# A change to a kernel

A Trainium2 kernel in Tile for eight cores. Each change is traced through the code before it is run; then its result is given, and at the end why.

## The inputs

From the reference program:

~~~python
D_MODEL = 1024
BATCH = 1
SEQ = 512
DEPTH = 2
GRID_W = 64
CTX_LEN = 256
E_CONV = 768
CONV_WIDTH = 31
E_FOURIER = 512
FOURIER_GROUPS = 4
E_REC = 768
REC_HEADS = 6
REC_KEY = E_REC // REC_HEADS
REC_VAL = E_REC // REC_HEADS
CHUNK = 32
N_BRANCH = 3
EPS = 1e-6
K_MAX = 1.0 - 1e-6
_SPLIT_SIZES = (E_CONV, E_CONV, E_CONV,
                E_FOURIER, E_FOURIER,
                E_REC, E_REC, E_REC, E_REC, E_REC,
                N_BRANCH * D_MODEL)
D_IN = 3 * E_CONV + 2 * E_FOURIER + 5 * E_REC + N_BRANCH * D_MODEL
kernel_name = "hybrid_conv_fourier_hgrn2_dit_block"
_drawn_inputs = setup_float32
def setup_float32(seed: int = 0) -> dict:
    key = jax.random.key(0)
    ks = jax.random.split(key, 24)
    def nrm(k, shape, scale):
        return jax.random.normal(k, shape, jnp.float32) * scale
    return {
        "x": nrm(ks[0], (BATCH, SEQ, D_MODEL), 1.0),
        "c": nrm(ks[1], (BATCH, D_MODEL), 1.0),
        "ctx": nrm(ks[2], (BATCH, CTX_LEN, D_MODEL), 1.0),
        "c_ctx": nrm(ks[3], (D_MODEL,), 1.0),
        "w_ada": nrm(ks[4], (DEPTH, D_MODEL, 3 * D_MODEL), 0.5 * D_MODEL ** -0.5),
        "b_ada": nrm(ks[5], (DEPTH, 3 * D_MODEL), 0.02),
        "norm_g": 1.0 + nrm(ks[6], (DEPTH, D_MODEL), 0.02),
        "w_in": nrm(ks[7], (DEPTH, D_MODEL, D_IN), D_MODEL ** -0.5),
        "conv_w": nrm(ks[8], (DEPTH, CONV_WIDTH, 1, E_CONV), CONV_WIDTH ** -0.5),
        "conv_b": nrm(ks[9], (DEPTH, E_CONV), 0.02),
        "conv_ln_g": 1.0 + nrm(ks[10], (DEPTH, E_CONV), 0.02),
        "conv_ln_b": nrm(ks[11], (DEPTH, E_CONV), 0.02),
        "rec_lb": nrm(ks[12], (2, DEPTH, E_REC), 0.5),
        "rec_norm_g": 1.0 + nrm(ks[13], (DEPTH, E_REC), 0.02),
        "w_pa": nrm(ks[14], (DEPTH, E_CONV, D_MODEL), E_CONV ** -0.5),
        "w_pb": nrm(ks[15], (DEPTH, E_FOURIER, D_MODEL), E_FOURIER ** -0.5),
        "w_pc": nrm(ks[16], (DEPTH, E_REC, D_MODEL), E_REC ** -0.5),
        "w_out": nrm(ks[17], (DEPTH, D_MODEL, D_MODEL), D_MODEL ** -0.5),
        "final_g": 1.0 + nrm(ks[18], (D_MODEL,), 0.02),
    }
def setup_float32(seed=0):
    import zlib
    import numpy as np
    out = dict(_drawn_inputs(seed))
    spreads = {}
    factors = {'ctx': 8.0,
     'c_ctx': 8.0,
     'b_ada': 3.797,
     'norm_g': 7.487,
     'conv_b': 8.0,
     'conv_ln_g': 21.452,
     'conv_ln_b': 23.277,
     'rec_lb': 2.737,
     'rec_norm_g': 8.0,
     'final_g': 8.497}
    for name, (base, spread) in spreads.items():
        noise = np.random.default_rng([zlib.crc32(name.encode()), seed]).standard_normal(out[name].shape)
        drawn = base * np.exp(spread * noise) if base else spread * noise
        out[name] = __import__('jax').numpy.asarray(drawn.astype(out[name].dtype))
    for name, factor in factors.items():
        out[name] = (out[name] * factor).astype(out[name].dtype)
    return out
def setup_inputs():
    return {k: jnp.asarray(v).astype(jnp.bfloat16) for k, v in setup_float32(0).items()}
~~~

## The kernel

This version passes the check below. Parts that the changes do not touch are left out, as marked.

~~~python
import math
import ml_dtypes
import numpy as np
import concourse.bass as bass
from concourse import mybir
FP = mybir.dt.float32
BF = mybir.dt.bfloat16
U16 = mybir.dt.uint16
AF = mybir.ActivationFunctionType
OP = mybir.AluOpType
GROUPS = [list(range(8))]
EPS = 1e-6
LN_FMIN = float(math.log(1.0 - float(np.float32(1.0 - 1e-6))))
NEG_LN_KMAX = float(-math.log(float(np.float32(1.0 - 1e-6))))
A_VAL, A_GATE, A_Z, B_U, B_Z, Q_, FF, FB, I_, C_Z, GATES = (
    0, 768, 1536, 2304, 2816, 3328, 4096, 4864, 5632, 6400, 7168)
def input_shard_spec():
    all8 = ("core_a", "core_b", "hbm")
    return {
        "w_ada": (None, None, all8),
        "b_ada": (None, all8),
        "conv_w": (None, None, None, all8),
        "conv_b": (None, all8),
    }
def _tables():
    bf = ml_dtypes.bfloat16
    quarter = 256
# ... lines 28 to 32 left out
    emb = np.concatenate([
        np.broadcast_to(emb_r[:, None, :], (8, 64, 512)),
        np.broadcast_to(emb_c[None], (8, 64, 512))], -1).reshape(512, 1024).astype(np.float32)
    def dft(n):
        k = np.arange(n)
        ang = 2.0 * np.pi * ((k[:, None] * k[None, :]) % n) / n
        return np.cos(ang) / np.sqrt(n), np.sin(ang) / np.sqrt(n)
# ... lines 40 to 48 left out
    same = (s // 32) == (t // 32)
# ... lines 50 to 53 left out
    mm = np.stack([cf & ~rf, cf & rf, cb & ~rb, cb & rb]).astype(np.uint16)
# ... lines 55 to 57 left out
def kernel(tc, ins, outs):
    nc = tc.nc
    V, S, G, T = nc.vector, nc.scalar, nc.gpsimd, nc.tensor
# ... lines 61 to 66 left out
    with ExitStack() as es:
        cp = es.enter_context(tc.sbuf_pool(name="cp", bufs=1))
        wp = es.enter_context(tc.sbuf_pool(name="wp", bufs=1))
        s0p = tc.sbuf_pool(name="s0p", bufs=1)
        su = s0p.__enter__()
        ps = es.enter_context(tc.psum_pool(name="ps", bufs=1))
        def P_mm(dt=FP):
            return ps.tile([128, 1024 if dt == FP else 2048], dt, tag="mm", bufs=2, name="mm")
        def P_rc(dt=FP):
            return ps.tile([128, 1024 if dt == FP else 2048], dt, tag="rc", bufs=2, name="rc")
        def gather(dst, src, nm, pat, ns=5000):
            with tc.collective(replica_groups=GROUPS, shared_outs=[dst], sems=1, stream=nm) as cc:
                (recv,) = cc.sems
                inc = cc.remote_dma_broadcast_einops(dst, src, remote_sem=recv, repeat=pat)
                cc.wait_inc(recv, inc, acquire=[dst], expected_ns=ns)
        xo = su.tile([96, 1024], BF, tag="xo", name="xo")
        nc.sync.dma_start(out=xo[0:64, :], in_=ins["x"][0][bass.ds(pid * 64, 64), :])
        nc.sync.dma_start(out=xo[64:96, :], in_=ins["ctx"][0][bass.ds(pid * 32, 32), :])
        ident = cp.tile([128, 128], BF, name="ident")
        nc.scalar.dma_start(out=ident[:], in_=tab["ident"][:, :])
        cin = su.tile([16, 128], BF, name="cin")
        nc.scalar.dma_start(out=cin[0:8, :], in_=ins["c"][0, :].rearrange("(a p) -> a p", p=128))
        nc.scalar.dma_start(out=cin[8:16, :], in_=ins["c_ctx"][:].rearrange("(a p) -> a p", p=128))
        wada = [su.tile([128, 8, 384], BF, name="wada0", tag="wada0"),
                wp.tile([128, 8, 384], BF, name="wada1", tag="w_pc")]
        embo = su.tile([128, 8, 64], FP, tag="embo", name="embo")
        nc.sync.dma_start(out=embo[:], in_=tab["embT"][bass.ds(pid, 1), :, :].rearrange("o p (k t) -> (o p) k t", t=64))
        nc.sync.dma_start(out=wada[0][:], in_=ins["w_ada"][0].rearrange("(k p) n -> p k n", p=128))
        prmA = su.tile([32, 128], BF, name="prmA")
# ... lines 96 to 98 left out
        ones_m = cp.tile([128, 128], BF, name="ones_m")
        V.memset(ones_m[:], 1.0 / 1024.0)
        eps_t = cp.tile([128, 1], FP, name="eps_t")
# ... lines 102 to 104 left out
        cT = su.tile([128, 16], FP, name="cT")
        V.tensor_copy(cT[:], c_p[:, 0:16])
        cth = su.tile([128, 16], FP, name="cth")
        last_tanh = S.activation(cth[:], cT[:], AF.Tanh, scale=0.5)
        cs2 = su.tile([128, 16], FP, name="cs2")
        V.scalar_tensor_tensor(cs2[:], cth[:], 1.0, cT[:], OP.add, OP.mult)
        csl = cp.tile([128, 8, 2], BF, name="csl")
# ... lines 112 to 114 left out
        prA = cp.tile([128, 32], FP, name="prA")
        V.tensor_copy(prA[:], prA_p[:, 0:32])
        modT = [cp.tile([128, 8, 6], FP, name=f"modT{l}") for l in range(2)]
        def do_mod(l):
            mp = P_rc()
            for o in range(3):
                for k in range(8):
                    T.matmul(mp[:, 2 * o:2 * o + 2], lhsT=wada[l][:, k, 128 * o:128 * o + 128], rhs=csl[:, k, :],
                             start=(k == 0), stop=(k == 7), skip_group_check=True)
            ms_ = cp.tile([128, 6], FP, name=f"modsh{l}")
            V.tensor_tensor(ms_[:].rearrange("p (o v) -> p o v", v=2), mp[:, 0:6].rearrange("p (o v) -> p o v", v=2),
                            prA[:, 3 * l:3 * l + 3].unsqueeze(2).to_broadcast([128, 3, 2]), OP.add)
            gather(modT[l][:], ms_[:], f"mod{l}", "R p f -> S p R f")
        def mod_vecs(l):
            mv = modT[l][:].rearrange("p r (o v) -> p (r o) v", v=2)
            g = cp.tile([128, 8, 2], FP, name=f"g{l}")
            V.scalar_tensor_tensor(g[:], mv[:, 8:16, :], 1.0,
                                   prA[:, 6 + 8 * l:14 + 8 * l].unsqueeze(2).to_broadcast([128, 8, 2]), OP.add, OP.mult)
            return g, mv[:, 0:8, :], mv[:, 16:24, :]
# ... lines 134 to 137 left out
        xT = cp.tile([128, 8, 96], FP, name="xT")
        S.copy(xT[:, :, 64:96], xpv[:, :, 64:96])
        V.tensor_tensor(xT[:, :, 0:64], xpv[:, :, 0:64], embo[:], OP.add)
        hT = [cp.tile([128, 8, 2, 96], BF, name=f"hT{i}") for i in range(4)]
        msx_last = [None]
        def mean_square(sqs):
            mp = P_rc()
            for i, (t, n) in enumerate(sqs):
                for j in range(n):
                    m_ = T.matmul(mp[:, 0:96], lhsT=ones_m[:], rhs=t[:, j, :], start=(i == 0 and j == 0),
                             stop=(i == len(sqs) - 1 and j == n - 1))
            msx_last[0] = getattr(m_, "ins", m_)
            return mp
        sq0 = su.tile([128, 8, 96], BF, tag="sq0", name="sq0")
# ... lines 152 to 155 left out
        rs0 = su.tile([128, 96], FP, name="rs0")
# ... lines 157 to 160 left out
        xn0 = [su.tile([128, 2, 96], BF, name=f"xn0{i}") for i in range(4)]
# ... lines 162 to 165 left out
        MT = [("ff", [(FF + head * 128, 128)]), ("fb", [(FB + head * 128, 128)]), ("q", [(Q_ + head * 128, 128)]),
# ... lines 167 to 171 left out
        def load_win(l, res, sel_, after=None):
            d_ = None
            for nm, parts in MT[sel_]:
                t = wp.tile([128, 8, 128], BF, tag="wi", bufs=6, name=f"wi_{nm}{l}")
                if after is not None:
                    V.tensor_copy(t[0:1, 0, 0:1], after)
                    after = None
                o = 0
                for off, wd in parts:
                    d_ = nc.sync.dma_start(out=t[:, :, o:o + wd],
                                           in_=w_in[l][:, bass.ds(off, wd)].rearrange("(k p) n -> p k n", p=128))
                    o += wd
                res[nm] = t[:, :, 0:o]
            return d_
        win = {}
        load_win(0, win, slice(0, 2))
        prm = su.tile([128, 128], BF, name="prm")
        V.memset(prm[:], 0.0)
        nc.sync.dma_start(out=prm[0:62, 0:96], in_=ins["conv_w"][:, :, 0, :].rearrange("l w c -> (l w) c"))
        nc.sync.dma_start(out=prm[62:64, 0:96], in_=ins["conv_b"][:, :])
        for l in range(2):
            for g in range(3):
                nc.sync.dma_start(out=prm[31 * l + 8 * g:31 * l + 8 * g + 7, 96:128], in_=ins["conv_w"][l, 24:31, 0, 32 * g:32 * g + 32])
        nc.sync.dma_start(out=prm[64:80, 0:96], in_=ins["conv_ln_g"][:, :].rearrange("l (k p) -> (l k) p", p=96))
        nc.sync.dma_start(out=prm[80:96, 0:96], in_=ins["conv_ln_b"][:, :].rearrange("l (k p) -> (l k) p", p=96))
        nc.sync.dma_start(out=prm[96:100, :], in_=ins["rec_lb"].rearrange("d l c -> (d l) c")[:, bass.ds(head * 128, 128)])
        nc.sync.dma_start(out=prm[100:102, :], in_=ins["rec_norm_g"][:, bass.ds(head * 128, 128)])
        es.enter_context(tc.manual_schedule(engines={mybir.EngineType.SP}))
        dq = load_win(0, win, slice(2, 3), hT[0][0:1, 0, 0, 0:1])
        te = cp.tile([128, 128], BF, name="te")
        mask = cp.tile([128, 4, 128], U16, name="mask")
        identf = cp.tile([128, 128], FP, name="identf")
# ... lines 204 to 217 left out
        dg = cp.tile([128, 24, 96], BF, name="dg")
        G.memset(dg[96:128].bitcast(FP), 0.0)
        def make_dg(E, l):
            E.tensor_tensor(dg[0:96, :, :], ident[0:96, 0:96].unsqueeze(1).to_broadcast([96, 24, 96]),
                            prmT[0:96, 31 * l:31 * l + 24].unsqueeze(2).to_broadcast([96, 24, 96]), OP.mult)
            for g in range(3):
                E.tensor_tensor(dg[96:128, 8 * g:8 * g + 8, 32 * g:32 * g + 32],
                                ident[96:128, 96:128].unsqueeze(1).to_broadcast([32, 8, 32]),
                                prmT[96:128, 31 * l + 8 * g:31 * l + 8 * g + 8].unsqueeze(2).to_broadcast([32, 8, 32]), OP.mult)
        with tc.issue_after(getattr(aff_v, "ins", aff_v)), tc.issue_after(getattr(aff_s, "ins", aff_s)):
            prmT_p = P_rc(BF)
            T.transpose(prmT_p[:, 0:128], prm[:], ident[:])
            prmT = cp.tile([128, 128], FP, name="prmT")
            V.tensor_scalar(prmT[:, 0:62], prmT_p[:, 0:62], 0.5, None, OP.mult)
            V.tensor_copy(prmT[:, 62:128], prmT_p[:, 62:128])
            dlt = cp.tile([128, 2], FP, name="dlt")
            lbv = prmT[:, 96:100].rearrange("p (d l) -> p d l", l=2)
            V.tensor_tensor(dlt[:], lbv[:, :, 1], lbv[:, :, 0], OP.subtract)
            V.tensor_scalar(dlt[:], dlt[:], 40.0, -80.0, OP.min, OP.max)
            ed = cp.tile([128, 2], FP, name="ed")
            S.activation(ed[:], dlt[:], AF.Exp)
            nl1 = cp.tile([128, 2], FP, name="nl1")
            S.activation(nl1[:], ed[:], AF.Ln, bias=1.0)
            lb1 = cp.tile([128, 2], FP, name="lb1")
            V.tensor_tensor(lb1[:], dlt[:], nl1[:], OP.subtract)
            S.activation(lb1[:], lb1[:], AF.Exp)
        make_dg(G, 0)
        def load_mix(l, after=None):
            pa = wp.tile([96, 8, 1024], BF, tag="w_pa", name=f"w_pa{l}")
            pb = wp.tile([128, 8, 1024], BF, tag="w_pb", name=f"w_pb{l}")
            pc = wp.tile([128, 6, 1024], BF, tag="w_pc", name=f"w_pc{l}")
            if after is not None:
                for t in (pa, pb, pc):
                    V.tensor_copy(t[0:1, 0, 0:1], after)
            nc.sync.dma_start(out=pb[0:64], in_=ins["w_pb"][l].rearrange("(k p) n -> p k n", p=64))
            nc.sync.dma_start(out=pa[:], in_=ins["w_pa"][l].rearrange("(k p) n -> p k n", p=96))
            nc.sync.dma_start(out=pc[:], in_=ins["w_pc"][l].rearrange("(k p) n -> p k n", p=128))
            return pa, pb, pc
        ones_ln = cp.tile([96, 96], BF, name="ones_ln")
        V.memset(ones_ln[:], 1.0)
        ones_r = cp.tile([128, 128], BF, name="ones_r")
        V.memset(ones_r[:], 1.0 / 128.0)
        rmask = cp.tile([128, 768], BF, name="rmask")
        V.memset(rmask[:], 1.0)
        V.memset(rmask[:].rearrange("p (n c) -> p n c", c=128)[:, :, 0:1], 0.0)
        ux = cp.tile([128, 3, 542], BF, name="ux")
        uc = cp.tile([128, 3, 286], BF, name="uc")
        G.memset(ux[:].bitcast(FP), 0.0)
        G.memset(uc[:].bitcast(FP), 0.0)
        KB = [cp.tile([128, 4, 24, 32], BF, name=f"KB{d}") for d in range(2)]
        KR = [cp.tile([128, 24, 32], BF, name=f"KR{d}") for d in range(2)]
        K64 = [cp.tile([128, 6, 128], BF, name=f"K64{d}") for d in range(2)]
        K32 = [cp.tile([128, 6, 256], BF, name=f"K32{d}") for d in range(2)]
        Asb = [cp.tile([128, 6, 128], BF, name=f"Asb{d}") for d in range(2)]
# ... lines 272 to 278 left out
        last_nat = [None]
        def proj_nat(w, wd, l, psum, ctx=True):
            for k in range(8):
                h_ = hT[k // 2][:, :, k % 2, :]
                m_ = T.matmul(psum[0:wd, 0:512], lhsT=w[:, k, :], rhs=h_[:, :, 0:64], start=(k == 0), stop=(k == 7))
                if ctx:
                    m_ = T.matmul(psum[0:wd, 512:768], lhsT=w[:, k, :], rhs=h_[:, :, 64:96], start=(k == 0), stop=(k == 7))
            last_nat[0] = getattr(m_, "ins", m_)
        last_pe = [None]
        def proj_own(w, wd, l, psum):
            for k in range(8):
                h_ = hT[k // 2][:, :, k % 2, :]
                if l == 0:
                    for hh in range(2):
                        mm_ = T.matmul(psum[0:wd, 512 * hh:512 * hh + 384], lhsT=w[:, k], rhs=h_[:, 4 * hh:4 * hh + 4, :],
                                 start=(k == 0), stop=(k == 7))
                else:
                    mm_ = T.matmul(psum[0:wd, 0:512], lhsT=w[:, k], rhs=h_[:, :, 0:64], start=(k == 0), stop=(k == 7))
            last_pe[0] = getattr(mm_, "ins", mm_)
        def own_view(psum, wd, l):
            if l == 0:
                return psum[0:wd, :].rearrange("p (h c) -> p h c", h=2)[:, :, 0:384].rearrange("p h (r t) -> p h r t", t=96)
            return psum[0:wd, 0:512].rearrange("p (h r t) -> p h r t", h=2, t=64)
        def load_tab(l, after=None):
            t5 = sp.tile([128, 2, 4, 512], BF, tag="t5", name=f"t5{l}")
            t2 = sp.tile([128, 2, 2, 256], BF, tag="t2", name="t2") if l == 0 else None
            if after is not None:
                V.tensor_copy(t5[0:1, 0, 0, 0:1], after)
            for k in range(2):
                nc.sync.dma_start(out=t5[:, k], in_=tab["t5"][k].rearrange("(a p) t -> p a t", p=128))
            if l == 0:
                for k in range(2):
                    nc.sync.dma_start(out=t2[:, k], in_=tab["t2"][k].rearrange("(a p) t -> p a t", p=128))
            return t5, t2
        def layer(l, win, mixw, tabs, hook=None):
            t5, t2 = tabs
            nt = 96 if l == 0 else 64
            nch = 6 if l == 0 else 4
            NT = 768 if l == 0 else 512
            bufA = sp.tile([128, 8, 2, 96], BF, tag="bufA", name=f"bufA{l}")
            bufB = sp.tile([64, 8, 96], BF, tag="bufB", name=f"bufB{l}")
            bufG = sp.tile([128, 8, 3, 96], BF, tag="bufG", name=f"bufG{l}")
            rA = sp.tile([128, 8, 2, 96], BF, tag="rA", name=f"rA{l}")
            rB = sp.tile([64, 8, 96], BF, tag="rB", name=f"rB{l}")
            rG = sp.tile([128, 8, 3, 96], BF, tag="rG", name=f"rG{l}")
            rC = sp.tile([128, 8, 96], BF, tag="rC", name=f"rC{l}")
            def a2a(dst, src, nm):
                with tc.collective(replica_groups=GROUPS, shared_outs=[dst], sems=1, stream=nm) as cc:
                    (recv,) = cc.sems
                    pat = "R p S f -> S p R f" if len(src.shape) == 3 else "R p S a f -> S p R a f"
                    inc = cc.remote_dma_broadcast_einops(dst, src, remote_sem=recv, rearrange=pat)
                    cc.wait_inc(recv, inc, acquire=[dst], expected_ns=4500)
            zc, E, ab, cc_, Bd, decd = {}, {}, {}, {}, {}, {}
            for d, nm in enumerate(("ff", "fb")):
                zp = P_mm()
                proj_nat(win[nm], 128, l, zp)
                z = sp.tile([128, 768], FP, tag=f"z{d}", name="z")
                e = sp.tile([128, 768], FP, tag=f"e{d}", name="e")
# ... lines 337 to 343 left out
            q = sp.tile([128, 768], BF, tag="q", name="q")
# ... lines 345 to 348 left out
            v = sp.tile([128, 6, 128], BF, tag="v", name="v")
            vp = P_mm()
            proj_nat(win["v"], 128, l, vp)
            vT = sp.tile([128, 768], BF, tag="keT", name="vT")
            with tc.high_priority():
                S.copy(vT[:], vp[:, 0:768])
            vq = P_rc(BF)
            for n in range(6):
                T.transpose(vq[:, 128 * n:128 * n + 128], vT[:, 128 * n:128 * n + 128], ident[:])
            V.tensor_copy(v[:].rearrange("p n c -> p (n c)"), vq[:, 0:768])
            for d in range(2):
                fwd = d == 0
                Lg, u = E[d], zc[d]
                l1 = sp.tile([128, 24, 32], FP, tag="tmp", name="tmp", bufs=3)[:].rearrange("p a b -> p (a b)")
                ln_ = S.activation(l1, E[d][:], AF.Ln, bias=1.0)
                (V if d == 0 else G).tensor_tensor(u[:], zc[d][:], l1, OP.add)
                if l == 0:
                    V.tensor_scalar(Lg[:], l1, -1.0, LN_FMIN, OP.mult, OP.max)
                else:
                    ln_ = S.activation(E[d][:], E[d][:], AF.Ln, scale=lb1[:, d:d + 1], bias=1.0)
                    V.tensor_tensor(Lg[:], E[d][:], l1, OP.subtract)
                    V.tensor_scalar(Lg[:], Lg[:], LN_FMIN, None, OP.max)
# ... lines 371 to 373 left out
                b = sp.tile([128, 768], FP, tag=f"b{d}", name="b")
                V.tensor_tensor_scan(b[:], rmask[:], Lg[:], 0.0, OP.mult, OP.add)
                B = sp.tile([128, 6], FP, tag=f"B{d}", name="B")
# ... lines 377 to 382 left out
                dec = sp.tile([128, 6], FP, tag=f"dec{d}", name="dec")
# ... lines 384 to 387 left out
            sb = sp.tile([96, 8, 96], BF, tag="sqya", bufs=1, name="sb")[0:64].rearrange("p r t -> p (r t)")
            with tc.high_priority():
                tg = sp.tile([128, 768], FP, tag="f", bufs=3, name="tg")
# ... lines 391 to 394 left out
            with tc.high_priority():
                bu = sp.tile([128, 768], BF, tag="czs", name="bu")
# ... lines 397 to 412 left out
            for d in range(2):
# ... lines 414 to 418 left out
                ke = sp.tile([128, 6, 128], BF, tag="eq", name="ke", bufs=2)
                if fwd:
                    tmp = sp.tile([128, 24, 32], FP, tag="tmp", name="tmp", bufs=3)
# ... lines 422 to 429 left out
                keT = sp.tile([128, 6, 128], BF, tag="keT", name="keT")
# ... lines 431 to 439 left out
                stb = sp.tile([128, 6, 128], BF, tag=f"stb{d}", name="stb")
                prev = None
                before = {}
                for n in order[:-1]:
                    stt[n] = sp.tile([128, 128], FP, tag=f"st{d}", name="st", bufs=2)
# ... lines 445 to 452 left out
                qi = sp.tile([128, 6, 128], BF, tag=f"qi{d}", name="qi")
                eq = sp.tile([128, 768], BF, tag="eq", name="eq", bufs=2)
# ... lines 455 to 457 left out
                else:
                    tmp = sp.tile([128, 24, 32], FP, tag="tmp", name="tmp", bufs=3)
# ... lines 460 to 466 left out
                tmp = sp.tile([128, 24, 32], FP, tag="tmp", name="tmp", bufs=3)
# ... lines 468 to 472 left out
                q64 = sp.tile([128, 6, 64], BF, tag="q64", name="q64")
                eq = sp.tile([128, 768], BF, tag="eq", name="eq", bufs=2)
# ... lines 475 to 483 left out
                tmp = sp.tile([128, 24, 32], FP, tag="tmp", name="tmp", bufs=3)
# ... lines 485 to 491 left out
                q32 = sp.tile([128, 12, 32], BF, tag="q32", name="q32")
                eq = sp.tile([128, 768], BF, tag="eq", name="eq", bufs=2)
# ... lines 494 to 499 left out
                tmp = sp.tile([128, 24, 32], FP, tag="tmp", name="tmp", bufs=3)
                tv = tmp[:].rearrange("p a b -> p (a b)").rearrange("p (m c) -> p m c", c=8)
                G.tensor_tensor(tv[:, 0:n96], a96[:, 0:n96], a96[:, 0:n96, rb:rb + 1].to_broadcast([128, n96, 8]), OP.subtract)
                eq = sp.tile([128, 768], BF, tag="eq", name="eq", bufs=2)
                S.activation(eq[:, 0:NT], tmp[:].rearrange("p a b -> p (a b)")[:, 0:NT], AF.Exp)
                qb = sp.tile([128, 768], BF, tag="qb", name="qb")
# ... lines 506 to 508 left out
                for i in range(4):
# ... lines 510 to 512 left out
                    tmp = sp.tile([128, 24, 32], FP, tag="tmp", name="tmp", bufs=3)
# ... lines 514 to 558 left out
            with tc.high_priority():
                ucs = sp.tile([128, 6, 128], BF, tag="m", bufs=2, name="ucs")
# ... lines 561 to 578 left out
            with tc.high_priority():
                th = sp.tile([128, 768], FP, tag="f", bufs=3, name="th")
# ... lines 581 to 602 left out
            poA = sp.tile([128, 4, 1024], BF, tag="t5", name=f"w_poA{l}")
            wo = ins["w_out"][l].rearrange("(k p) n -> p k n", p=128)
            nc.sync.dma_start(out=poA[:], in_=wo[:, 0:4, :])
            a2a(rB[:, :, 0:nt], bufB[:, :, 0:nt], "B")
            czs = sp.tile([128, 768], BF, tag="czs", name="czs")
            czp = P_mm()
            proj_nat(win["cz"], 128, l, czp, ctx=(l == 0))
            with tc.high_priority():
                cth_ = sp.tile([128, 768], FP, tag="f", bufs=3, name="cth_")
                S.activation(cth_[:, 0:NT], czp[:, 0:NT], AF.Tanh, scale=0.5)
                V.scalar_tensor_tensor(czs[:, 0:NT], cth_[:, 0:NT], 1.0, czp[:, 0:NT], OP.add, OP.mult)
            op_ = P_rc()
            for n in range(nch):
                o = op_[:, 128 * n:128 * n + 128]
                todo = []
                for d in range(2):
                    todo.append((v[:, n, :], Asb[d][:, n, :]))
                    stb, qi, before = un[d]
                    if before[n] is not None:
                        todo.append((stb[:, before[n], :], qi[:, n, :]))
                for i, (a_, b_) in enumerate(todo):
                    T.matmul(o, lhsT=a_, rhs=b_, start=(i == 0), stop=(i == len(todo) - 1), skip_group_check=True)
            osq = sp.tile([128, 768], BF, tag="eq", bufs=2, name="osq")
            sqa = S.activation(osq[:, 0:NT], op_[:, 0:NT], AF.Square)
            with tc.issue_after(getattr(sqa, "ins", sqa)):
                S.preload_act_table_set("natural_log_exp_and_others")
            oz = sp.tile([128, 768], FP, tag="z0", name="oz")
            V.tensor_tensor(oz[:, 0:NT], op_[:, 0:NT], czs[:, 0:NT], OP.mult)
            mp = P_rc()
            T.matmul(mp[:, 0:512], lhsT=ones_r[:], rhs=osq[:, 0:512], start=True, stop=True)
            if l == 0:
                T.matmul(mp[:, 512:768], lhsT=ones_r[:], rhs=osq[:, 512:768], start=True, stop=True)
            rs = sp.tile([128, 768], FP, tag="e0", name="rs")
            S.activation(rs[:, 0:NT], mp[:, 0:NT], AF.Ln, bias=eps_t[:])
            S.activation(rs[:, 0:NT], rs[:, 0:NT], AF.Exp, scale=-0.5)
            def gate_tile(j):
                p = P_mm()
                proj_own(win[f"g{j}"], 128, l, p)
                with tc.high_priority():
                    S.copy(bufG[:, :, j, 0:nt].rearrange("p (h r) t -> p h r t", h=2), own_view(p, 128, l))
            gate_tile(0)
            mu = P_rc()
            with tc.issue_after(last_pe[0]):
                for r in range(8):
                    mm_ = T.matmul(mu[0:96, 0:nt], lhsT=ones_ln[:], rhs=rA[0:96, r, 0, 0:nt], start=(r == 0), stop=(r == 7))
            mus = sp.tile([96, 96], FP, tag="mus", name="mus")
            V.tensor_scalar(mus[:, 0:nt], mu[0:96, 0:nt], 1.0 / 768.0, None, OP.mult)
            xc = sp.tile([128, 768], FP, tag="f", bufs=3, name="xc")[0:96].rearrange("p (r t) -> p r t", t=96)
            xcs = V.tensor_tensor(xc[:, :, 0:nt], rA[0:96, :, 0, 0:nt], mus[:, 0:nt].unsqueeze(1).to_broadcast([96, 8, nt]), OP.subtract)
            sq = sp.tile([96, 8, 96], BF, tag="sqya", bufs=1, name="sq")
            with tc.issue_after(getattr(xcs, "ins", xcs)):
                rg = prmT[:, 100 + l:101 + l]
                bufC = sp.tile([128, 8, 96], BF, tag="qi1", name=f"bufC{l}")
                V.scalar_tensor_tensor(bufC[:, :, 0:64], oz[:, 0:512].rearrange("p (r t) -> p r t", t=64), rg,
                                       rs[:, 0:512].rearrange("p (r t) -> p r t", t=64), OP.mult, OP.mult)
                if l == 0:
                    V.scalar_tensor_tensor(bufC[:, :, 64:96], oz[:, 512:768].rearrange("p (r t) -> p r t", t=32), rg,
                                           rs[:, 512:768].rearrange("p (r t) -> p r t", t=32), OP.mult, OP.mult)
                a2a(rC[:, :, 0:nt], bufC[:, :, 0:nt], "C")
            S.activation(sq[:, :, 0:nt], xc[:, :, 0:nt], AF.Square)
            with tc.issue_after(getattr(mm_, "ins", mm_)):
                gate_tile(1)
            var = P_rc()
            with tc.issue_after(last_pe[0]):
                for r in range(8):
                    mv_ = T.matmul(var[0:96, 0:nt], lhsT=ones_ln[:], rhs=sq[:, r, 0:nt], start=(r == 0), stop=(r == 7))
            rst = sp.tile([96, 96], FP, tag="rst", name="rst")
            S.activation(rst[:, 0:nt], var[0:96, 0:nt], AF.Ln, scale=1.0 / 768.0, bias=eps_t[0:96])
            S.activation(rst[:, 0:nt], rst[:, 0:nt], AF.Exp, scale=-0.5)
            V.tensor_tensor(xc[:, :, 0:nt], xc[:, :, 0:nt], rst[:, 0:nt].unsqueeze(1).to_broadcast([96, 8, nt]), OP.mult)
            for r in range(8):
                V.tensor_scalar(xc[:, r, 0:nt], xc[:, r, 0:nt], prmT[0:96, 64 + 8 * l + r:65 + 8 * l + r],
                                prmT[0:96, 80 + 8 * l + r:81 + 8 * l + r], OP.mult, OP.add)
            tl = sp.tile([128, 768], FP, tag="f", bufs=3, name="tl")[0:96].rearrange("p (r t) -> p r t", t=96)
            ln_tanh = S.activation(tl[:, :, 0:nt], xc[:, :, 0:nt], AF.Tanh, scale=0.5)
            V.tensor_tensor(xc[:, :, 0:nt], xc[:, :, 0:nt], rA[0:96, :, 1, 0:nt], OP.mult)
            ya = sp.tile([96, 8, 96], BF, tag="sqya", bufs=1, name="ya")
            V.scalar_tensor_tensor(ya[:, :, 0:nt], tl[:, :, 0:nt], 1.0, xc[:, :, 0:nt], OP.add, OP.mult)
            with tc.issue_after(getattr(mv_, "ins", mv_)):
                gate_tile(2)
            if hook is not None:
                hook()
            a2a(rG[:, :, :, 0:nt], bufG[:, :, :, 0:nt], "Gt")
            def gview(br):
                return rG[:, :, :, 0:nt].rearrange("p r j t -> p (r j) t")[:, 8 * br:8 * br + 8, :]
            gth = {}
            for br in (1, 2, 0):
                gth[br] = sp.tile([128, 8, 96], BF, tag=("czs", "stb0", "stb1")[br], name="gth")
                gt_ = S.activation(gth[br][:, :, 0:nt], gview(br), AF.Tanh, scale=0.5)
            def branch(kt, lhs, rhs, br):
                m = sp.tile([128, 8, 96], BF, tag="m", bufs=2, name="m")
                for hh in range(2):
                    yp = (P_mm if hh == 0 else P_rc)()
                    yv = yp[:, 0:4 * nt].rearrange("p (j t) -> p j t", t=nt)
                    for j in range(4):
                        for r in range(kt):
                            T.matmul(yv[:, j, :], lhsT=lhs(r, 4 * hh + j), rhs=rhs(r), start=(r == 0), stop=(r == kt - 1), skip_group_check=True)
                    V.scalar_tensor_tensor(m[:, 4 * hh:4 * hh + 4, 0:nt], gth[br][:, 4 * hh:4 * hh + 4, 0:nt], 1.0, yv, OP.add, OP.mult)
                return m
            js = lambda w: (lambda r, j: w[:, r, 128 * j:128 * j + 128])
            mb_ = branch(8, js(pb[0:64]), lambda r: rB[:, r, 0:nt], 1)
            poB = wp.tile([128, 4, 1024], BF, tag="w_pb", name=f"w_poB{l}")
            nc.sync.dma_start(out=poB[:], in_=wo[:, 4:8, :])
            def po(k):
                return (poA if k < 4 else poB)[:, k % 4, :]
            mc_ = branch(6, js(pc), lambda r: rC[:, r, 0:nt], 2)
            V.tensor_tensor(mb_[:, :, 0:nt], mc_[:, :, 0:nt], mb_[:, :, 0:nt], OP.add)
            ma_ = branch(8, js(pa), lambda r: ya[:, r, 0:nt], 0)
            yT = sp.tile([128, 8, 96], BF, tag="keT", name="yT")
            for hh in range(2):
                hs = slice(4 * hh, 4 * hh + 4)
                V.scalar_tensor_tensor(yT[:, hs, 0:nt], ma_[:, hs, 0:nt], 0.5, mb_[:, hs, 0:nt], OP.mult, OP.add)
            with tc.issue_after(getattr(ln_tanh, "ins", ln_tanh)), tc.issue_after(getattr(gt_, "ins", gt_)):
                S.preload_act_table_set("natural_log_exp_and_others")
            ow = [P_mm(), P_mm(), P_rc()]
            if l == 0:
                t1 = sp.tile([128, 768], FP, tag="e1", name="t1")[:].rearrange("p (j t) -> p j t", t=96)
                xg = sp.tile([128, 768], FP, tag="z0", name="xg")[:].rearrange("p (j t) -> p j t", t=96)
                sqx = sp.tile([128, 768], BF, tag="q", name="sqx")[:].rearrange("p (j t) -> p j t", t=96)
# ... lines 722 to 737 left out
                rsx = sp.tile([128, 96], FP, tag="mus", name="rsx")
                S.activation(rsx[:], msx[:, 0:96], AF.Ln, bias=eps_t[:])
                ex_ = S.activation(rsx[:], rsx[:], AF.Exp, scale=-0.5)
                hwn = sp.tile([128, 8, 96], BF, tag="qi0", name="hown")
                for pi in range(4):
                    hs = slice(2 * pi, 2 * pi + 2)
                    V.tensor_tensor(xg[:, hs, :], xg[:, hs, :], rsx[:].unsqueeze(1).to_broadcast([128, 2, 96]), OP.mult)
                    for vv, sl, n_ in streams:
                        hw_ = V.tensor_tensor(hwn[:, hs, sl], xg[:, hs, sl], s1[:, hs, vv:vv + 1].to_broadcast([128, 2, n_]), OP.add)
                    gather(hT[pi][:], hwn[:, hs, :], f"H{pi}", "R p k t -> S p R k t")
                with tc.issue_after(msx_last[0]), tc.issue_after(getattr(ex_, "ins", ex_)), tc.issue_after(getattr(hw_, "ins", hw_)):
                    xr_p = P_mm()
                    for k in range(8):
                        T.transpose(xr_p[0:64, 128 * k:128 * k + 128], xT[:, k, 0:64], identf[:])
                    xrow = [sp.tile([64, 512], FP, tag=("t2", "xrow")[i], name="xrow") for i in range(2)]
                    for i in range(2):
                        S.copy(xrow[i][:], xr_p[0:64, 512 * i:512 * i + 512])
                    gcol = sp.tile([128, 8, 64], BF, tag="qb", name="gcol")
                    V.tensor_scalar(gcol[:], gate1[:, :, 0:1].to_broadcast([128, 8, 64]), 0.25, None, OP.mult)
                    gr_p = P_mm()
                    for k in range(8):
                        T.matmul(gr_p[0:64, 128 * k:128 * k + 128], lhsT=gcol[:, k, :], rhs=ident[:], start=True, stop=True, skip_group_check=True)
                    gt1 = sp.tile([64, 1024], BF, tag="gt1", name="gt1")
                    S.copy(gt1[:], gr_p[0:64, :])
                nxt["xrow"], nxt["gt1"] = xrow, gt1
            else:
                xrow, gt1 = nxt["xrow"], nxt["gt1"]
                fg = wp.tile([64, 1024], BF, tag="wi", bufs=6, name="fg")
                nc.sync.dma_start(out=fg[:], in_=ins["final_g"][:].partition_broadcast(64))
                ssx = sp.tile([64, 5], FP, tag="ssx", name="ssx")
                xfg = [sp.tile([128, 768], FP, tag="f", bufs=3, name="xfg")[0:64, 0:512] for _ in range(2)]
                for pi, (c0, c1) in enumerate(((0, 512), (512, 768), (768, 1024))):
                    n_, hh = c1 - c0, c0 // 512
                    xr_ = xrow[hh][:, c0 % 512:c0 % 512 + n_]
                    for j in range(8):
                        T.matmul(ow[pi][0:64, 0:n_], lhsT=yT[:, j, 0:64], rhs=po(j)[:, c0:c1], start=(j == 0), stop=(j == 7))
                    tx = sp.tile([128, 24, 32], FP, tag="tmp", bufs=3, name="tx")[:].rearrange("p a b -> p (a b)")[0:64, 0:n_]
# ... lines 775 to 782 left out
                for hh in range(2):
                    cs_ = slice(512 * hh, 512 * hh + 512)
                    xf = sp.tile([64, 512], BF, tag="eq", bufs=2, name="xf")
                    V.tensor_scalar(xf[:], xfg[hh], ssx[:, 4:5], None, OP.mult)
                    allx = wp.tile([64, 8, 512], BF, tag=("w_pa", "w_pc")[hh], name="allx")
                    gather(allx[:], xf[:], f"O{hh}", "R p f -> S p R f")
                    nc.sync.dma_start(out=outs[0][0].rearrange("(r p) d -> p r d", p=64)[:, :, cs_], in_=allx[:])
        def k32v(K, n, h):
            return K[:, n, 0:128] if h == 0 else K[:, n, 128:256]
        s0p.__exit__(None, None, None)
        sp = es.enter_context(tc.sbuf_pool(name="sp", bufs=1, reuse_waits="tile"))
        tab0 = load_tab(0)
        load_win(0, win, slice(6, 12))
        nxt = {"win": {}}
        def mid0():
            do_mod(1)
            nxt["mod"] = mod_vecs(1)
            return load_mix(0)
        def end0():
            load_win(1, nxt["win"], slice(0, 6))
        layer(0, win, mid0, tab0, end0)
# ... lines 804 to 809 left out
~~~

## The check

Each version is built for the chip and then run in the instruction-level simulator with its race detector on. The run must end, and the outputs must be finite and agree with the reference within bounds. A version can fail by a data race, a semaphore race, a deadlock, NaN or inf, wrong values, a read of memory that it has not written, or a refusal by the build. The simulator fills memory that was never written with NaN and refuses most reads of bytes that still belong to an earlier tile. Tile gives a tile its slot at its first write; tiles of one tag take their slots in the order in which the code first writes them, while other ready work may be reordered; a deadlock over slots is found when the kernel is built.

## Change 1, to the kernel above

~~~diff
--- before.py
+++ after.py
@@ -224,24 +224,6 @@
                 E.tensor_tensor(dg[96:128, 8 * g:8 * g + 8, 32 * g:32 * g + 32],
                                 ident[96:128, 96:128].unsqueeze(1).to_broadcast([32, 8, 32]),
                                 prmT[96:128, 31 * l + 8 * g:31 * l + 8 * g + 8].unsqueeze(2).to_broadcast([32, 8, 32]), OP.mult)
-        with tc.issue_after(getattr(aff_v, "ins", aff_v)), tc.issue_after(getattr(aff_s, "ins", aff_s)):
-            prmT_p = P_rc(BF)
-            T.transpose(prmT_p[:, 0:128], prm[:], ident[:])
-            prmT = cp.tile([128, 128], FP, name="prmT")
-            V.tensor_scalar(prmT[:, 0:62], prmT_p[:, 0:62], 0.5, None, OP.mult)
-            V.tensor_copy(prmT[:, 62:128], prmT_p[:, 62:128])
-            dlt = cp.tile([128, 2], FP, name="dlt")
-            lbv = prmT[:, 96:100].rearrange("p (d l) -> p d l", l=2)
-            V.tensor_tensor(dlt[:], lbv[:, :, 1], lbv[:, :, 0], OP.subtract)
-            V.tensor_scalar(dlt[:], dlt[:], 40.0, -80.0, OP.min, OP.max)
-            ed = cp.tile([128, 2], FP, name="ed")
-            S.activation(ed[:], dlt[:], AF.Exp)
-            nl1 = cp.tile([128, 2], FP, name="nl1")
-            S.activation(nl1[:], ed[:], AF.Ln, bias=1.0)
-            lb1 = cp.tile([128, 2], FP, name="lb1")
-            V.tensor_tensor(lb1[:], dlt[:], nl1[:], OP.subtract)
-            S.activation(lb1[:], lb1[:], AF.Exp)
-        make_dg(G, 0)
         def load_mix(l, after=None):
             pa = wp.tile([96, 8, 1024], BF, tag="w_pa", name=f"w_pa{l}")
             pb = wp.tile([128, 8, 1024], BF, tag="w_pb", name=f"w_pb{l}")
@@ -260,6 +242,24 @@
         rmask = cp.tile([128, 768], BF, name="rmask")
         V.memset(rmask[:], 1.0)
         V.memset(rmask[:].rearrange("p (n c) -> p n c", c=128)[:, :, 0:1], 0.0)
+        prmT = cp.tile([128, 128], FP, name="prmT")
+        dlt = cp.tile([128, 2], FP, name="dlt")
+        ed = cp.tile([128, 2], FP, name="ed")
+        nl1 = cp.tile([128, 2], FP, name="nl1")
+        lb1 = cp.tile([128, 2], FP, name="lb1")
+        def params():
+            prmT_p = P_rc(BF)
+            T.transpose(prmT_p[:, 0:128], prm[:], ident[:])
+            V.tensor_scalar(prmT[:, 0:62], prmT_p[:, 0:62], 0.5, None, OP.mult)
+            V.tensor_copy(prmT[:, 62:128], prmT_p[:, 62:128])
+            lbv = prmT[:, 96:100].rearrange("p (d l) -> p d l", l=2)
+            V.tensor_tensor(dlt[:], lbv[:, :, 1], lbv[:, :, 0], OP.subtract)
+            V.tensor_scalar(dlt[:], dlt[:], 40.0, -80.0, OP.min, OP.max)
+            S.activation(ed[:], dlt[:], AF.Exp)
+            S.activation(nl1[:], ed[:], AF.Ln, bias=1.0)
+            V.tensor_tensor(lb1[:], dlt[:], nl1[:], OP.subtract)
+            S.activation(lb1[:], lb1[:], AF.Exp)
+            make_dg(G, 0)
         ux = cp.tile([128, 3, 542], BF, name="ux")
         uc = cp.tile([128, 3, 286], BF, name="uc")
         G.memset(ux[:].bitcast(FP), 0.0)
@@ -312,6 +312,8 @@
             return t5, t2
         def layer(l, win, mixw, tabs, hook=None):
             t5, t2 = tabs
+            if l == 1:
+                gate1 = nxt["mod"][2]
             nt = 96 if l == 0 else 64
             nch = 6 if l == 0 else 4
             NT = 768 if l == 0 else 512
@@ -356,6 +358,16 @@
             for n in range(6):
                 T.transpose(vq[:, 128 * n:128 * n + 128], vT[:, 128 * n:128 * n + 128], ident[:])
             V.tensor_copy(v[:].rearrange("p n c -> p (n c)"), vq[:, 0:768])
+            if l == 0:
+                params()
+            else:
+                gcol = sp.tile([128, 8, 64], BF, tag="qb", name="gcol")
+                G.tensor_scalar(gcol[:], gate1[:, :, 0:1].to_broadcast([128, 8, 64]), 0.25, None, OP.mult)
+                gr_p = P_rc()
+                for k in range(8):
+                    T.matmul(gr_p[0:64, 128 * k:128 * k + 128], lhsT=gcol[:, k, :], rhs=ident[:], start=True, stop=True, skip_group_check=True)
+                gt1 = sp.tile([64, 1024], BF, tag="gt1", name="gt1")
+                S.copy(gt1[:], gr_p[0:64, :])
             for d in range(2):
                 fwd = d == 0
                 Lg, u = E[d], zc[d]
@@ -609,32 +621,49 @@
             proj_nat(win["cz"], 128, l, czp, ctx=(l == 0))
             with tc.high_priority():
                 cth_ = sp.tile([128, 768], FP, tag="f", bufs=3, name="cth_")
-                S.activation(cth_[:, 0:NT], czp[:, 0:NT], AF.Tanh, scale=0.5)
+                cz_tanh = S.activation(cth_[:, 0:NT], czp[:, 0:NT], AF.Tanh, scale=0.5)
                 V.scalar_tensor_tensor(czs[:, 0:NT], cth_[:, 0:NT], 1.0, czp[:, 0:NT], OP.add, OP.mult)
-            op_ = P_rc()
-            for n in range(nch):
-                o = op_[:, 128 * n:128 * n + 128]
-                todo = []
-                for d in range(2):
-                    todo.append((v[:, n, :], Asb[d][:, n, :]))
-                    stb, qi, before = un[d]
-                    if before[n] is not None:
-                        todo.append((stb[:, before[n], :], qi[:, n, :]))
-                for i, (a_, b_) in enumerate(todo):
-                    T.matmul(o, lhsT=a_, rhs=b_, start=(i == 0), stop=(i == len(todo) - 1), skip_group_check=True)
-            osq = sp.tile([128, 768], BF, tag="eq", bufs=2, name="osq")
-            sqa = S.activation(osq[:, 0:NT], op_[:, 0:NT], AF.Square)
-            with tc.issue_after(getattr(sqa, "ins", sqa)):
-                S.preload_act_table_set("natural_log_exp_and_others")
-            oz = sp.tile([128, 768], FP, tag="z0", name="oz")
-            V.tensor_tensor(oz[:, 0:NT], op_[:, 0:NT], czs[:, 0:NT], OP.mult)
-            mp = P_rc()
-            T.matmul(mp[:, 0:512], lhsT=ones_r[:], rhs=osq[:, 0:512], start=True, stop=True)
-            if l == 0:
-                T.matmul(mp[:, 512:768], lhsT=ones_r[:], rhs=osq[:, 512:768], start=True, stop=True)
-            rs = sp.tile([128, 768], FP, tag="e0", name="rs")
-            S.activation(rs[:, 0:NT], mp[:, 0:NT], AF.Ln, bias=eps_t[:])
-            S.activation(rs[:, 0:NT], rs[:, 0:NT], AF.Exp, scale=-0.5)
+            preload = S.preload_act_table_set
+            with tc.issue_after(getattr(cz_tanh, "ins", cz_tanh)):
+                preload("natural_log_exp_and_others")
+            onm = {}
+            def out_norm():
+                op_ = P_rc()
+                for n in range(nch):
+                    o = op_[:, 128 * n:128 * n + 128]
+                    todo = []
+                    for d in range(2):
+                        todo.append((v[:, n, :], Asb[d][:, n, :]))
+                        stb, qi, before = un[d]
+                        if before[n] is not None:
+                            todo.append((stb[:, before[n], :], qi[:, n, :]))
+                    for i, (a_, b_) in enumerate(todo):
+                        T.matmul(o, lhsT=a_, rhs=b_, start=(i == 0), stop=(i == len(todo) - 1), skip_group_check=True)
+                osq = sp.tile([128, 768], BF, tag="eq", bufs=2, name="osq")
+                S.activation(osq[:, 0:NT], op_[:, 0:NT], AF.Square)
+                oz = sp.tile([128, 768], FP, tag="z0", name="oz")
+                V.tensor_tensor(oz[:, 0:NT], op_[:, 0:NT], czs[:, 0:NT], OP.mult)
+                mp = P_rc()
+                mp_ = T.matmul(mp[:, 0:512], lhsT=ones_r[:], rhs=osq[:, 0:512], start=True, stop=True)
+                if l == 0:
+                    mp_ = T.matmul(mp[:, 512:768], lhsT=ones_r[:], rhs=osq[:, 512:768], start=True, stop=True)
+                rs = sp.tile([128, 768], FP, tag="e0", name="rs")
+                S.activation(rs[:, 0:NT], mp[:, 0:NT], AF.Ln, bias=eps_t[:])
+                S.activation(rs[:, 0:NT], rs[:, 0:NT], AF.Exp, scale=-0.5)
+                onm.update(oz=oz, rs=rs, last=getattr(mp_, "ins", mp_))
+            def send_c():
+                oz, rs = onm["oz"], onm["rs"]
+                rg = prmT[:, 100 + l:101 + l]
+                bufC = sp.tile([128, 8, 96], BF, tag="qi1", name=f"bufC{l}")
+                V.scalar_tensor_tensor(bufC[:, :, 0:64], oz[:, 0:512].rearrange("p (r t) -> p r t", t=64), rg,
+                                       rs[:, 0:512].rearrange("p (r t) -> p r t", t=64), OP.mult, OP.mult)
+                if l == 0:
+                    V.scalar_tensor_tensor(bufC[:, :, 64:96], oz[:, 512:768].rearrange("p (r t) -> p r t", t=32), rg,
+                                           rs[:, 512:768].rearrange("p (r t) -> p r t", t=32), OP.mult, OP.mult)
+                a2a(rC[:, :, 0:nt], bufC[:, :, 0:nt], "C")
+                return bufC
+            if l == 0:
+                out_norm()
             def gate_tile(j):
                 p = P_mm()
                 proj_own(win[f"g{j}"], 128, l, p)
@@ -650,15 +679,9 @@
             xc = sp.tile([128, 768], FP, tag="f", bufs=3, name="xc")[0:96].rearrange("p (r t) -> p r t", t=96)
             xcs = V.tensor_tensor(xc[:, :, 0:nt], rA[0:96, :, 0, 0:nt], mus[:, 0:nt].unsqueeze(1).to_broadcast([96, 8, nt]), OP.subtract)
             sq = sp.tile([96, 8, 96], BF, tag="sqya", bufs=1, name="sq")
-            with tc.issue_after(getattr(xcs, "ins", xcs)):
-                rg = prmT[:, 100 + l:101 + l]
-                bufC = sp.tile([128, 8, 96], BF, tag="qi1", name=f"bufC{l}")
-                V.scalar_tensor_tensor(bufC[:, :, 0:64], oz[:, 0:512].rearrange("p (r t) -> p r t", t=64), rg,
-                                       rs[:, 0:512].rearrange("p (r t) -> p r t", t=64), OP.mult, OP.mult)
-                if l == 0:
-                    V.scalar_tensor_tensor(bufC[:, :, 64:96], oz[:, 512:768].rearrange("p (r t) -> p r t", t=32), rg,
-                                           rs[:, 512:768].rearrange("p (r t) -> p r t", t=32), OP.mult, OP.mult)
-                a2a(rC[:, :, 0:nt], bufC[:, :, 0:nt], "C")
+            if l == 0:
+                with tc.issue_after(getattr(xcs, "ins", xcs)):
+                    bufC = send_c()
             S.activation(sq[:, :, 0:nt], xc[:, :, 0:nt], AF.Square)
             with tc.issue_after(getattr(mm_, "ins", mm_)):
                 gate_tile(1)
@@ -680,13 +703,17 @@
             V.scalar_tensor_tensor(ya[:, :, 0:nt], tl[:, :, 0:nt], 1.0, xc[:, :, 0:nt], OP.add, OP.mult)
             with tc.issue_after(getattr(mv_, "ins", mv_)):
                 gate_tile(2)
+            if l == 1:
+                with tc.issue_after(last_pe[0]):
+                    out_norm()
+                bufC = send_c()
             if hook is not None:
                 hook()
             a2a(rG[:, :, :, 0:nt], bufG[:, :, :, 0:nt], "Gt")
             def gview(br):
                 return rG[:, :, :, 0:nt].rearrange("p r j t -> p (r j) t")[:, 8 * br:8 * br + 8, :]
             gth = {}
-            for br in (1, 2, 0):
+            for br in ((1, 2, 0) if l == 0 else (1, 0, 2)):
                 gth[br] = sp.tile([128, 8, 96], BF, tag=("czs", "stb0", "stb1")[br], name="gth")
                 gt_ = S.activation(gth[br][:, :, 0:nt], gview(br), AF.Tanh, scale=0.5)
             def branch(kt, lhs, rhs, br):
@@ -705,13 +732,18 @@
             nc.sync.dma_start(out=poB[:], in_=wo[:, 4:8, :])
             def po(k):
                 return (poA if k < 4 else poB)[:, k % 4, :]
-            mc_ = branch(6, js(pc), lambda r: rC[:, r, 0:nt], 2)
-            V.tensor_tensor(mb_[:, :, 0:nt], mc_[:, :, 0:nt], mb_[:, :, 0:nt], OP.add)
-            ma_ = branch(8, js(pa), lambda r: ya[:, r, 0:nt], 0)
             yT = sp.tile([128, 8, 96], BF, tag="keT", name="yT")
+            if l == 0:
+                mc_ = branch(6, js(pc), lambda r: rC[:, r, 0:nt], 2)
+                V.tensor_tensor(mb_[:, :, 0:nt], mc_[:, :, 0:nt], mb_[:, :, 0:nt], OP.add)
+                ma_ = branch(8, js(pa), lambda r: ya[:, r, 0:nt], 0)
+            else:
+                ma_ = branch(8, js(pa), lambda r: ya[:, r, 0:nt], 0)
+                V.scalar_tensor_tensor(mb_[:, :, 0:nt], ma_[:, :, 0:nt], 0.5, mb_[:, :, 0:nt], OP.mult, OP.add)
+                ma_ = branch(6, js(pc), lambda r: rC[:, r, 0:nt], 2)
             for hh in range(2):
                 hs = slice(4 * hh, 4 * hh + 4)
-                V.scalar_tensor_tensor(yT[:, hs, 0:nt], ma_[:, hs, 0:nt], 0.5, mb_[:, hs, 0:nt], OP.mult, OP.add)
+                V.scalar_tensor_tensor(yT[:, hs, 0:nt], ma_[:, hs, 0:nt], 0.5 if l == 0 else 1.0, mb_[:, hs, 0:nt], OP.mult, OP.add)
             with tc.issue_after(getattr(ln_tanh, "ins", ln_tanh)), tc.issue_after(getattr(gt_, "ins", gt_)):
                 S.preload_act_table_set("natural_log_exp_and_others")
             ow = [P_mm(), P_mm(), P_rc()]
@@ -744,7 +776,7 @@
                     V.tensor_tensor(xg[:, hs, :], xg[:, hs, :], rsx[:].unsqueeze(1).to_broadcast([128, 2, 96]), OP.mult)
                     for vv, sl, n_ in streams:
                         hw_ = V.tensor_tensor(hwn[:, hs, sl], xg[:, hs, sl], s1[:, hs, vv:vv + 1].to_broadcast([128, 2, n_]), OP.add)
-                    gather(hT[pi][:], hwn[:, hs, :], f"H{pi}", "R p k t -> S p R k t")
+                    gather(hT[pi][:], hwn[:, hs, :], f"K{pi}", "R p k t -> S p R k t")
                 with tc.issue_after(msx_last[0]), tc.issue_after(getattr(ex_, "ins", ex_)), tc.issue_after(getattr(hw_, "ins", hw_)):
                     xr_p = P_mm()
                     for k in range(8):
@@ -752,16 +784,9 @@
                     xrow = [sp.tile([64, 512], FP, tag=("t2", "xrow")[i], name="xrow") for i in range(2)]
                     for i in range(2):
                         S.copy(xrow[i][:], xr_p[0:64, 512 * i:512 * i + 512])
-                    gcol = sp.tile([128, 8, 64], BF, tag="qb", name="gcol")
-                    V.tensor_scalar(gcol[:], gate1[:, :, 0:1].to_broadcast([128, 8, 64]), 0.25, None, OP.mult)
-                    gr_p = P_mm()
-                    for k in range(8):
-                        T.matmul(gr_p[0:64, 128 * k:128 * k + 128], lhsT=gcol[:, k, :], rhs=ident[:], start=True, stop=True, skip_group_check=True)
-                    gt1 = sp.tile([64, 1024], BF, tag="gt1", name="gt1")
-                    S.copy(gt1[:], gr_p[0:64, :])
-                nxt["xrow"], nxt["gt1"] = xrow, gt1
+                nxt["xrow"] = xrow
             else:
-                xrow, gt1 = nxt["xrow"], nxt["gt1"]
+                xrow = nxt["xrow"]
                 fg = wp.tile([64, 1024], BF, tag="wi", bufs=6, name="fg")
                 nc.sync.dma_start(out=fg[:], in_=ins["final_g"][:].partition_broadcast(64))
                 ssx = sp.tile([64, 5], FP, tag="ssx", name="ssx")
~~~

### Trace

1. Hunks in order.
 - H1 removes the early block: the `prmT_p` transpose, `prmT`, `dlt`, `ed`, `nl1`, `lb1`, `make_dg(G, 0)`, and its two `issue_after` edges.
 - H2 allocates `prmT`, `dlt`, `ed`, `nl1`, `lb1` in `cp` and wraps the work in `params()`.
 - H3 binds `gate1 = nxt["mod"][2]` for `l == 1`.
 - H4 calls `params()` in layer 0 after the `v` transposes. In layer 1 it builds `gcol` (tag `qb`, GpSimd), `gr_p` (tag `rc`) and `gt1` there.
 - H5 puts the table preload behind `cz_tanh` and wraps the output norm as `out_norm()` (tags `rc`, `eq`, `z0`, `e0`) and `send_c()` (tag `qi1`).
 - H5 to H7 call these at the old place for layer 0, and after `gate_tile(2)` for layer 1. The `gth` order becomes 1, 0, 2 in layer 1.
 - H8 reorders the branch sums in layer 1.
 - H9 renames stream `H{pi}` to `K{pi}`.
 - H10 removes the old `gcol`/`gr_p`/`gt1` and the `nxt["gt1"]` hand-over.

2. `out_norm` in layer 1, tags. Could a tile that it reads already have been replaced? It reads `v`, `Asb`, `stb`, `qi` and `czs`. The later claimants are `gth[1]` on `stb0`, `gth[2]` on `stb1`, `gth[0]` on `czs`, and `bufC` on `qi1`. The call stands before the loop `for br in ((1, 2, 0) if l == 0 else (1, 0, 2))`, and `bufC` is written in `send_c()` after it. Every claimant is written later in code order than the reads, so each waits for them. `oz` on `z0` and `rs` on `e0` have no other claimant in the printed part of layer 1 between the old and new places. `osq` on `eq` precedes the `xf` tiles.

3. PSUM of `out_norm`. The `rc` order in layer 1 becomes `mu`, `var`, `op_`, `mp`, then the second tile of each branch. `mu` is consumed by `mus` and `var` by the `rst` Ln, and neither needs `op_`. With nt = 64, `op_` has nch = 4 blocks of 128 fp32 columns, 512 columns, exactly one 2 KiB bank. The group for n = 0 finishes before n = 1 begins, and the same holds up to n = 3. A start clears only the bits of closed groups, and the Trainium skill's PSUM page says that such a clear leaves data in place. `tc.issue_after(last_pe[0])` adds TensorE edges to earlier `gate_tile(2)` matmuls, which depend on nothing in `out_norm`. No cycle.

4. Layer 1 gate row. `gate1` is `mv[:, 16:24, :]`, shape [128, 8, 2], and `gate1[:, :, 0:1]` broadcasts to [128, 8, 64]. `G.tensor_scalar` reads and writes SBUF only, so GpSimd is legal as far as the memory it touches goes. For k = 0, `gcol[:, 0, :]` transposed against `ident` gives [64, 128] in columns 0–127 of `gr_p`. k = 3 ends at column 511, k = 4 opens the second bank, and k = 7 ends at 1023. Each group has one matmul. `S.copy` then writes `gt1`, local to layer 1, in place of the `nxt["gt1"]` read. `nxt["mod"]` is assigned in `mid0`, passed as layer 0's `mixw`; its call site is not printed. On `qb`, `gcol` now stands before layer 1's own `qb` tiles, and its matmuls need none of them.

5. Layer 1 arithmetic. Before: `yT = 0.5*ma + (mb + mc)`. After: `mb = 0.5*ma + mb`, then `ma_` is rebound to the C branch and `yT = 1.0*ma_ + mb`. The sums agree. Tag `m` has two slots: `mb_` holds one, the first `ma_` frees the other after the `scalar_tensor_tensor`, and the C branch takes it. `rC` is received by the `"C"` exchange in `send_c()`, before its branch.

6. Preload and streams. Square needs no particular expensive set, and the skill's ScalarE page says a pass of the compiler back end loads the table that an activation needs. Moving the preload alters timing, not the function evaluated. `K0` to `K3` are used by one call each in the printed code; the omitted first gathers cannot be compared. No printed line waits on the name `H{pi}`.

7. `params()` operands. `prmT`, `dlt`, `ed`, `nl1`, `lb1` and `dg` are in `cp`, open to the end, and written before the printed layer readers: `lb1` is read only when `l == 1`, and `prmT[:, 100 + l:101 + l]` in `send_c` comes later. The omitted lines before the layer cannot be checked for `prmT`. The remaining input is `prm[:]`.

8. Where does `prm` live? `prm = su.tile([128, 128], BF, name="prm")`, and `su` is `s0p.__enter__()`. No hunk moves it. The tail executes `s0p.__exit__(None, None, None)`, then `sp = es.enter_context(tc.sbuf_pool(name="sp", bufs=1, reuse_waits="tile"))`, then `tab0 = load_tab(0)`, and only then `layer(0, ...)`. So `T.transpose(prmT_p[:, 0:128], prm[:], ident[:])` is recorded after the owning pool was closed and its space handed to `sp`. In the passing kernel this transpose was recorded well before the exit.

9. What orders that read? A tile's release depends on all its accessors, so `prm` cannot be released before the transpose. An `sp` tile over those bytes must wait for that release. The transpose needs an `rc` slot: `prmT_p` follows `vq` in tag `rc`, and earlier `rc` tiles must be written first. `vq` is written from `vT`, an `sp` tile on `keT`. The `mm` ring before it drains through the printed `sp` tiles `z` and `q`. If any of these, or another `sp` tile needed before them, lies on `prm`'s 256 bytes per partition, the chain closes: its first write waits for `prm`, `prm` waits for the transpose, and the transpose waits for `vq`, which waits for that tile.

10. Which `sp` tile lies there? The printed `su` tiles before `prm` sum to 2048 + 256 + 6144 + 2048 + 256 + 192 + 1536 + 384 + 1536 = 14400 bytes, and omitted lines may add more. If `sp` starts at the same base in code order, `t5` ends at 8192, `t2` at 10240, `bufA` at 13312, `bufB` at 14848 and `bufG` at 19456. That layout would put `prm` under `bufB` or `bufG`. `bufG` is first written by gate tiles after the transpose, and `bufB` is sent late, so no cycle would close there. The total and the layout rule are not printed, so this neither proves nor removes the cycle. If the new pool waits for every tile under its range, `z` is enough to close it. If the exit freed `prm` without counting the late reader, the transpose would meet bytes given to another tile.

11. Weighing. The `out_norm` move, the gate row, the sums and the preload close on their lines. The one unsound access is the read of `prm` after `s0p.__exit__`, with new `sp` writes required before it. Because releases wait for all accessors, the leading form is a slot cycle found by the build. A read of bytes owned by another tile ranks next, and a pass is possible if the overlapping tiles are all late ones. Forecast: deadlock.

Verdict before the run: it deadlocks (chance of passing: 27 in 100).

### Result

The version deadlocked.

~~~text
concourse.bass_interp.DeadlockException: Deadlock detected!
Tile mm_414 (needed by I-415, InstMatmult from kernel.py::283) is waiting for a slot of tag 'mm' (without tag= or offset=, a tile's tag is its name) of pool 'ps' (bufs=2); all of that tag's slots are held by mm_371, mm_392.
If the tiles on a line above must be live at the same time, raise bufs= for their tag or give some of them another tag.
Core 0, ins I-341, BassTilePoolBoundary (release boundary of pool s0p) from kernel.py::817 deadlocked waiting for instruction I-461, InstMatmult from kernel.py::252 to complete in instruction I-341
Core 0, ins I-341, BassTilePoolBoundary (release boundary of pool s0p) from kernel.py::817 deadlocked waiting for instruction I-2456, BassTileRelease from test.py::544 to start in instruction I-341
Core 0, ins I-342, BassTilePoolBoundary (alloc boundary of pool sp) from kernel.py::818 deadlocked waiting for instruction I-341, BassTilePoolBoundary (release boundary of pool s0p) from kernel.py::817 to start in instruction I-342
Core 0, ins I-347, InstDMACopy from kernel.py::308 deadlocked waiting for instruction I-342, BassTilePoolBoundary (alloc boundary of pool sp) from kernel.py::818 to complete in instruction I-347
Core 0, ins I-348, InstDMACopy from kernel.py::308 deadlocked waiting for instruction I-342, BassTilePoolBoundary (alloc boundary of pool sp) from kernel.py::818 to complete in instruction I-348
Core 0, ins I-348, InstDMACopy from kernel.py::308 deadlocked waiting for instruction I-347, InstDMACopy from kernel.py::308 to start in instruction I-348
Core 0, ins I-349, InstDMACopy from kernel.py::311 deadlocked waiting for instruction I-342, BassTilePoolBoundary (alloc boundary of pool sp) from kernel.py::818 to complete in instruction I-349
Core 0, ins I-349, InstDMACopy from kernel.py::311 deadlocked waiting for instruction I-348, InstDMACopy from kernel.py::308 to start in instruction I-349
[cut]
~~~

## Trying a fix

Steps 8 to 10: I-341, the release boundary of `s0p`, waits for I-461, the `prm` transpose in `params()`. I-342 of `sp` waits for I-341, so `mm_371` and `mm_392` cannot drain and `mm_414` starves. The message is cut. `prm` must outlive `s0p`; idle tag `w_pa` costs no space.

~~~diff
--- before.py
+++ after.py
@@ -186,5 +186,5 @@
         win = {}
         load_win(0, win, slice(0, 2))
-        prm = su.tile([128, 128], BF, name="prm")
+        prm = wp.tile([128, 128], BF, tag="w_pa", name="prm")
         V.memset(prm[:], 0.0)
         nc.sync.dma_start(out=prm[0:62, 0:96], in_=ins["conv_w"][:, :, 0, :].rearrange("l w c -> (l w) c"))
~~~

With `prm` in `wp`, the `s0p` boundary no longer needs the late transpose. Its 256 bytes fit in the 16384 of `w_pa`, next claimed by `load_mix(0)` through `mid0`, likely called after `params()`; `wada1` borrows `w_pc` in the same way. Risks are an earlier left-out use of `w_pa`, a left-out read of `prmT` before `params()`, and a second fault in the layer 1 reordering. A pass is the likelier result. Chance of passing: 77 in 100.

The patched version passed the check.

The run confirms that moving `prm` out of `s0p` cures the fault in the check; it was not run on a chip. The fear of a second fault was unfounded for these inputs. That `mid0` comes after `params()` was a guess at left-out lines, still unshown. "Steps 8 to 10" credits too much: step 10 also says "no cycle would close there", which is false. The whole change stays. The patch adds an order: if `mid0` follows `params()`, `pa` may not load before the transpose has read `prm`. No other printed line reads an `s0p` tile after the exit.

## Why change 1 failed

The rule comes from the boundary lines of the message: the alloc boundary of the next pool on the closed pool's bytes waits for the closed pool's release boundary, and that waits for the accessors of the closed pool's tiles, whether or not their bytes overlap a new tile. Before the change the transpose was recorded ahead of the exit and needed no `sp` tile, so the boundary could clear.

On a chip. The build stops while the instructions are being ordered, so no program exists and nothing reaches a chip.

The trace in hindsight. The forecast was right. Step 8 decided it by finding `prm` read after its pool's exit; step 9 supplied the `rc`–`vq`–`vT` chain. The message is cut before it shows what the transpose waits for, so that half of the cycle is read from the code.

Step 9 is too narrow in "An `sp` tile over those bytes must wait", which is true of such a tile but makes overlap the test. The boundary of `sp` waits for the whole `s0p` release, so overlap of that tile is not the condition.

Step 10 is false in "no cycle would close there": placement under `bufB` or `bufG` deadlocks as well. Its 14400-byte sum recounts correctly but does not matter, and its layout was a guess.

Step 11 is false in "a pass is possible if the overlapping tiles are all late ones".

Steps 4, 6 and 7 left points resting on omitted lines; the pass of the patched version shows no fault there in the check, though it does not print those lines.

To carry over. When work is moved past a pool's exit, check the pool of every tile it still reads. If that work itself depends on tiles of the pool opened next, the release boundary of the old pool and the alloc boundary of the new one can close a cycle.
